# A change to a kernel

A Trainium2 kernel in Tile for eight cores. Each change is traced through the code before it is run; then its result is given, and at the end why.

## The inputs

From the reference program:

~~~python
D_MODEL = 2048
BATCH = 1
SEQ = 1024
DEPTH = 1
GRID_W = 64
CTX_LEN = 256
Q_BLOCK = 128
HEAD_DIM = 128
BRANCH_W = 512
N_BRANCHES = 4
MIX_W = N_BRANCHES * BRANCH_W
A_HEADS = 4
A_KV_HEADS = 2
B_HEADS = 4
NA_KH = 8
NA_KW = 16
C_HEADS = 4
C_KV_HEADS = 2
WINDOW = 128
D_HEADS = 4
MLA_KV_RANK = 512
MLA_NOPE = 128
MLA_ROPE = 64
MLA_V = 128
MLA_QK = MLA_NOPE + MLA_ROPE
ROPE_THETA = 10000.0
EPS = 1e-6
IN_SPLITS = (
    A_HEADS * HEAD_DIM, A_KV_HEADS * HEAD_DIM, A_KV_HEADS * HEAD_DIM, BRANCH_W,
    B_HEADS * HEAD_DIM, B_HEADS * HEAD_DIM, B_HEADS * HEAD_DIM, BRANCH_W,
    C_HEADS * HEAD_DIM, C_KV_HEADS * HEAD_DIM, C_KV_HEADS * HEAD_DIM, BRANCH_W,
    D_HEADS * MLA_QK, MLA_KV_RANK, MLA_ROPE, BRANCH_W,
)
IN_COLS = sum(IN_SPLITS)
kernel_name = 'hybrid_parallel_heads_flow_block'
_drawn_inputs = setup_float32
def setup_float32(seed: int = 0) -> dict:
    key = jax.random.key(0)
    ks = jax.random.split(key, 22)
    f32 = jnp.float32
    def normal(k, shape, scale=1.0):
        return scale * jax.random.normal(k, shape, f32)
    def gain(k, shape):
        return 1.0 + 0.05 * jax.random.normal(k, shape, f32)
    D = D_MODEL
    return {
        'x': normal(ks[0], (BATCH, SEQ, D)),
        'c': normal(ks[1], (BATCH, D)),
        'ctx': normal(ks[2], (BATCH, CTX_LEN, D)),
        'c_ctx': normal(ks[3], (D,)),
        'norm_g': gain(ks[4], (DEPTH, D)),
        'w_ada': normal(ks[5], (DEPTH, D, 3 * D), 0.5 * D ** -0.5),
        'b_ada': normal(ks[6], (DEPTH, 3 * D), 0.01),
        'w_in': normal(ks[7], (DEPTH, D, IN_COLS), D ** -0.5),
        'w_out': normal(ks[8], (DEPTH, MIX_W, D), MIX_W ** -0.5),
        'a_q_g': gain(ks[9], (DEPTH, HEAD_DIM)),
        'a_k_g': gain(ks[10], (DEPTH, HEAD_DIM)),
        'b_q_g': gain(ks[11], (DEPTH, HEAD_DIM)),
        'b_k_g': gain(ks[12], (DEPTH, HEAD_DIM)),
        'b_rpb': normal(ks[13], (DEPTH, B_HEADS, 2 * NA_KH - 1, 2 * NA_KW - 1), 0.1),
        'c_q_g': gain(ks[14], (DEPTH, HEAD_DIM)),
        'c_k_g': gain(ks[15], (DEPTH, HEAD_DIM)),
        'c_sink': normal(ks[16], (DEPTH, C_HEADS), 0.5),
        'd_q_g': gain(ks[17], (DEPTH, MLA_QK)),
        'd_k_g': gain(ks[18], (DEPTH, MLA_QK)),
        'd_kv_g': gain(ks[19], (DEPTH, MLA_KV_RANK)),
        'd_w_uk': normal(ks[20], (DEPTH, MLA_KV_RANK, D_HEADS * MLA_NOPE), MLA_KV_RANK ** -0.5),
        'd_w_uv': normal(ks[21], (DEPTH, MLA_KV_RANK, D_HEADS * MLA_V), MLA_KV_RANK ** -0.5),
    }
def setup_float32(seed=0):
    import zlib
    import numpy as np
    out = dict(_drawn_inputs(seed))
    spreads = {}
    factors = {'ctx': 5.967,
     'norm_g': 8.0,
     'b_ada': 8.0,
     'a_q_g': 8.0,
     'a_k_g': 8.0,
     'b_q_g': 8.0,
     'b_k_g': 8.0,
     'b_rpb': 8.0,
     'c_q_g': 8.0,
     'c_k_g': 8.0,
     'c_sink': 8.0,
     'd_q_g': 8.0,
     'd_k_g': 8.0,
     'd_kv_g': 8.0,
     'd_w_uk': 8.0}
    for name, (base, spread) in spreads.items():
        noise = np.random.default_rng([zlib.crc32(name.encode()), seed]).standard_normal(out[name].shape)
        drawn = base * np.exp(spread * noise) if base else spread * noise
        out[name] = __import__('jax').numpy.asarray(drawn.astype(out[name].dtype))
    for name, factor in factors.items():
        out[name] = (out[name] * factor).astype(out[name].dtype)
    return out
def setup_inputs():
    return {k: jnp.asarray(v).astype(jnp.bfloat16) for k, v in setup_float32(0).items()}
~~~

## The kernel

This version passes the check below. Parts that the changes do not touch are left out, as marked.

~~~python
import ml_dtypes
import numpy as np
from concourse import bass, mybir
from concourse.libnrt import PhysicalAddress, get_dma_mask_from_physical, logical_to_physical_core_id
BF = mybir.dt.bfloat16
FP = mybir.dt.float16
F32 = mybir.dt.float32
ACTF = mybir.ActivationFunctionType
ALU = mybir.AluOpType
AX = mybir.AxisListType
ds = bass.ds
EPS = 1e-6
# ... lines 13 to 15 left out
B_PAIRS = [(j, k) for j in range(4) for k in B_TILES[j]]
# ... lines 17 to 50 left out
        for i, dl in enumerate((-1, 1)):
# ... lines 52 to 55 left out
def kernel(tc, ins, outs):
    nc = tc.nc
    out = outs[0]
    V, S, T, G = nc.vector, nc.scalar, nc.tensor, nc.gpsimd
# ... lines 60 to 63 left out
    hp = (pid // 2) % 2
# ... lines 65 to 85 left out
    with P as P:
        def sb(shape, dt, name):
            return P.tile(shape, dt, name=name)
        mod = sb([128, 8, 8], F32, "mod")
# ... lines 90 to 92 left out
        sac = sb([128, 2, 3, 256], FP, "sac")
        ra = sb([128, 10, 256], FP, "ra")
        rc = sb([128, 7, 256], FP, "rc")
        sbb = sb([128, 5, 256], FP, "sbb")
# ... lines 97 to 101 left out
        epst = sb([128, 1], F32, "epst")
# ... lines 103 to 109 left out
        t2b = sb([128, 6, 128], BF, "t2b")
        snk = sb([128, 1], F32, "snk")
        mbt = sb([128, len(B_PAIRS), 128], BF, "mbt")
        mct = sb([128, 2, 128], BF, "mct")
        W1 = P.tile([128, 16, 512], BF, name="W1", tag="wb")
        def rsqrt(o, ss):
            S.activation(o, ss, ACTF.Sqrt, bias=epst[:, 0:1])
            V.reciprocal(o, o)
        right = tc.sbuf_pool(name="right", bufs=1, side="right")
        RP = right.__enter__()
        W3 = RP.tile([128, 16, 512], BF, name="W3", tag="wa3")
        hT = RP.tile([128, 16, 640], FP, name="hT")
# ... lines 122 to 127 left out
        hS = rt([128, 16, 256], FP, "hS")
        hD = rt([128, 16, 128], FP, "hD")
# ... lines 130 to 147 left out
        ) as cc, tc.manual_schedule(engines=engines):
# ... lines 149 to 177 left out
            with st_pool as SP, tc.psum_pool(name="ps_start", bufs=1) as PS:
# ... lines 179 to 238 left out
                def stats(t):
                    xn = SP.tile([128, 2048], FP, name="xn", bufs=3)
                    xns[t] = xn
                    S.activation(xn[:], xb[t][:], ACTF.Square, scale=2048.0 ** -0.5, accum_out=ssx[:, t:t + 1])
                    rsqrt(rsx[:, t:t + 1], ssx[:, t:t + 1])
                    V.tensor_scalar(xn[:], xb[t][:], rsx[:, t:t + 1], None, ALU.mult)
                def transp(t):
                    xn = xns[t]
                    for hf in range(2):
                        pt = PS.tile([128, 8, 128], FP, name="pt", tag="tr", bufs=3)
                        for k8 in range(8):
                            k = hf * 8 + k8
                            T.transpose(pt[:, k8, :], xn[:, k * 128:(k + 1) * 128], identf[:])
                        V.tensor_copy(hT[:, hf * 8:(hf + 1) * 8, t * 128:(t + 1) * 128], pt[:])
# ... lines 253 to 259 left out
                def gains(which):
                    for c0, c1 in which:
                        pg = PS.tile([128, 512], F32, name="pg", tag="tr", bufs=3)
                        T.matmul(pg[:, 0:c1 - c0], orow[:], row[:, c0:c1], start=True, stop=True)
                        if c0 == 0:
                            V.tensor_scalar(gq[:, 0:384], pg[:, 0:384], 128.0 ** -0.5, None, ALU.mult)
                            V.tensor_scalar(gq[:, 384:512], pg[:, 384:512], 192.0 ** -0.5, None, ALU.mult)
                        elif c0 == 512:
                            V.tensor_scalar(gq[:, 512:576], pg[:, 0:64], 192.0 ** -0.5, None, ALU.mult)
                            V.tensor_copy(grow[:, 576:960], pg[:, 64:448])
                        elif c0 == 960:
                            V.tensor_copy(grow[:, 960:1152], pg[:, 0:192])
                            V.tensor_copy(snk[:], pg[:, 192:193])
                        else:
                            V.tensor_copy(grow[:, c0:c1], pg[:, 0:c1 - c0])
                stats(4)
                transp(4)
                stats(0)
                transp(0)
                gains([(512, 960), (960, 1154)])
                for c4 in range(4):
                    ada(c4)
                smv = sm[:].rearrange("p (kk w) -> p kk w", kk=2)
                for kk in range(2):
                    V.tensor_scalar(smv[:, kk, 0:2], pa[2 + kk][:], b1[:, kk:kk + 1], ct[:, 32 + kk:33 + kk], ALU.add, ALU.mult)
                    last = V.tensor_scalar(smv[:, kk, 2:4], pa[kk][:], ct[:, 34 + kk:35 + kk], None, ALU.add)
                for c2 in range(2):
                    for i, off in enumerate((512, 4096, 768, 4352)):
                        load_w(W3[:, :, i * 128:(i + 1) * 128], j * 128 + off, 128, c2)
                bulk(out=uk[:, :, 0:128], in_=kp(ins["d_w_uk"][0][:, ds(h * 128, 128)]))
                bulk(out=uk[:, :, 128:256], in_=kp(ins["d_w_uv"][0][:, ds(h * 128, 128)]))
                for c2 in range(2):
                    for i, off in enumerate((0, 3584, 1536, 2048)):
                        load_w(W1[:, :, i * 128:(i + 1) * 128], h * 128 + off, 128, c2)
# ... lines 294 to 296 left out
                cc.remote_dma_broadcast_einops(mod[:], sm[:], remote_sem=s_mod, repeat="R p f -> S p R f")
                cc.wait_inc(s_mod, 16, acquire=[mod[:]])
                for i in range(2):
                    o = i * 128
                    G.tensor_tensor(t1k[:, :, o:o + 128], rk[:, :, 0:128], bc(gk[:, o:o + 128], 2), ALU.mult)
                    G.tensor_tensor(t2k[:, :, o:o + 64], rk[:, :, 128:192], bc(gk[:, o + 64:o + 128], 2), ALU.mult)
                    G.tensor_tensor(t2k[:, :, o + 64:o + 128], rk[:, :, 192:256], bc(gk[:, o:o + 64], 2), ALU.mult)
                G.tensor_tensor(t1r[:], rr[:, 0:64], gkd[:, 128:192], ALU.mult)
# ... lines 305 to 310 stand in the diff
                    G.tensor_tensor(t1q[:, :, o:o + 128], rq[:, :, 0:128], bc(gq[:, o:o + 128], 4), ALU.mult)
                    G.tensor_tensor(t2q[:, :, o:o + 64], rq[:, :, 128:192], bc(gq[:, o + 64:o + 128], 4), ALU.mult)
                    G.tensor_tensor(t2q[:, :, o + 64:o + 128], rq[:, :, 192:256], bc(gq[:, o:o + 64], 4), ALU.mult)
                G.tensor_copy(t1q[:, :, 256:512], bc(gq[:, 256:512], 4))
# ... lines 315 to 340 stand in the diff
            flip = rt([128, 128], BF, "flip")
            tall = rt([128, 1152], BF, "tall")
            tall2 = rt([128, 1152], BF, "tall2")
            nc.sync.dma_start(out=mct[:].rearrange("p a b -> p (a b)"), in_=mc_d[ds(u, 1), :, :].rearrange("a p f -> (a p) f"))
            nc.sync.dma_start(out=mbt[:].rearrange("p a b -> p (a b)"), in_=mb_d[ds(u, 1), :, :].rearrange("a p f -> (a p) f"))
            Wg = RP.tile([128, 16, 512], BF, name="Wg", tag="wa3")
            for c2 in range(2):
                for i, off in enumerate((1024, 4608, 6464, 3072)):
                    load_w(Wg[:, :, i * 128:(i + 1) * 128], h * 128 + off, 128, c2)
            mid = tc.sbuf_pool(name="mid", bufs=1)
# ... lines 351 to 355 left out
            sg = sb([128, 4, 512], BF, "sg")
# ... lines 357 to 359 left out
            vd = sb([128, 10, 128], BF, "vd")
            xr = sb([128, 4, 512], BF, "xr")
            for t in range(4):
                nc.sync.dma_start(out=xr[:, t, :], in_=ins["x"][0, ds(u * ((7 - 2 * t) * 128) + t * 128, 128), ds(h * 512, 512)])
            with tc.sbuf_pool(name="work", bufs=2) as WK, tc.psum_pool(name="ps_proj", bufs=1) as PS:
                def acc():
                    return PS.tile([128, 512], F32, name="acc", tag="acc", bufs=6)
                def trp():
                    return PS.tile([128, 1024], FP, name="trp", tag="trp", bufs=2)
                clock = [0.0]
                pending = []
                def tick(w):
                    clock[0] += w
                    while pending and pending[0][0] <= clock[0]:
                        pending.pop(0)[1]()
# ... lines 375 to 377 left out
                def group(items):
                    for c in range(2):
                        for ps, lhs, rhs, n in items:
# ... lines 381 to 394 stand in the diff
                                    ps[:, 0:nh * 128].rearrange("p (a b) -> p a b", b=128),
                                    r[:, 0:nh].unsqueeze(2).broadcast_to([128, nh, 128]), ALU.mult)
                def rope_heads(outap, n, t2, nh, hd):
                    half = hd // 2
                    v = WK.tile([128, 256], FP, name="ropev")
# ... lines 400 to 402 left out
                    V.tensor_tensor(v3[:, :, 0:half], n3[:, :, half:hd], t3[:, :, 0:half], ALU.mult)
                    V.tensor_tensor(v3[:, :, half:hd], n3[:, :, 0:half], t3[:, :, half:hd], ALU.mult)
                    V.tensor_tensor(outap, outap, v[:, 0:nh * hd], ALU.add)
                stages = []
                def lat(i):
                    st = {}
                    def mm():
                        st["ps"], st["pk"] = acc(), acc()
                        lhs = (lambda k: hD[:, k, :]) if i == 0 else (lambda k: hT[:, k, 512:640])
# ... lines 412 to 414 left out
                        return []
                    def vec():
                        ps, pk = st["ps"], st["pk"]
# ... lines 418 to 424 stand in the diff
                        sq2 = WK.tile([128, 64], F32, name="sq2")
                        S.activation(sq2[:], pk[:, 0:64], ACTF.Square, scale=192.0 ** -0.5,
                                     accum_out=sd[:, i, 576:578].bitcast(F32))
                        if i == 0:
                            kr = WK.tile([128, 64], FP, name="kr")
                            S.copy(kr[:], pk[:, 0:64])
                            V.tensor_tensor(sd[:, i, 512:576], kr[:], t1r[:], ALU.mult)
                            rope_heads(sd[:, i, 512:576], kr[:], t2r[:], 1, 64)
                        else:
                            V.tensor_tensor(sd[:, i, 512:576], pk[:, 0:64], gkd[:, 128:192], ALU.mult)
                        V.memset(sd[:, i, 578:580], 0.0)
                    def tr():
                        tp = trp()
                        for k in range(4):
                            T.transpose(tp[:, k * 128:(k + 1) * 128], st["n"][:, k * 128:(k + 1) * 128], identf[:])
                        V.tensor_copy(sd[:, i, 0:512], tp[:, 0:512])
                        if i == 0:
                            def mk_d(r):
                                res = []
                                for x in range(8):
                                    d = r ^ x
                                    if r < 2:
                                        res.append((d, sd_[:], rd_[:, 2 * r:2 * r + 2, :], s_d))
                                    else:
                                        res.append((d, sd_[:, 0, :], rd_[:, r + 2, :], s_d))
                                return res
                            send_arms(mk_d)
                            cc.wait_inc(s_d, 96, acquire=[rd_[:]])
                    return mm, vec, tr
                def kv(i):
                    st = {}
                    def mm():
                        st["ps"] = acc()
                        lhs = (lambda k: hT[:, k, 512:640]) if i == 0 else (lambda k: hS[:, k, (i - 1) * 128:i * 128])
                        return [(st["ps"][:], lhs, lambda k: W3[:, k, :], 512)]
# ... lines 460 to 467 stand in the diff
                        if i == 0:
                            V.tensor_tensor(kk_[:], n[:, 0:256], gk[:, 0:256], ALU.mult)
# ... lines 470 to 476 stand in the diff
                        for b in range(2):
                            T.transpose(tp[:, b * 128:(b + 1) * 128], st["kk"][:, b * 128:(b + 1) * 128], identf[:])
                        V.tensor_copy(sac[:, :, i, 0:128], tp[:, 0:256].rearrange("p (a b) -> p a b", b=128))
                        if i == 2:
                            send_arms(mk_ac)
                            cc.wait_inc(s_ac, 128, acquire=[ra[:], rc[:]])
                    return mm, vec, tr
                def mk_ac(r):
# ... lines 485 to 487 left out
                    for d in order:
                        if hps == 0:
                            res.append((d, sac[:, 0, :, :], ra[:, us * 3:us * 3 + 3, :], s_ac))
                        else:
                            res.append((d, sac[:, 0, 1:3, :], ra[:, 6 + us * 2:8 + us * 2, :], s_ac))
                        if d % 2 == us:
                            if hps == 0:
                                res.append((d, sac[:, 1, :, :], rc[:, 0:3, :], s_ac))
                            else:
                                res.append((d, sac[:, 1, 1:3, :], rc[:, 3:5, :], s_ac))
                        elif hps == 0:
                            res.append((d, sac[:, 1, 0, :], rc[:, 5, :], s_ac))
                        else:
                            res.append((d, sac[:, 1, 2, :], rc[:, 6, :], s_ac))
                    return res
                def q1(t):
                    st = {}
                    def mm():
                        st["ps"] = acc()
                        return [(st["ps"][:], lambda k: hT[:, k, t * 128:(t + 1) * 128], lambda k: W1[:, k, :], 512)]
# ... lines 508 to 515 stand in the diff
                        stt(V, kb[:], ps[:, 384:512], r[:, 3:4], gk[:, 256:384], ALU.mult, ALU.mult)
                        qq = WK.tile([128, 384], FP, name="qq", bufs=4)
                        V.tensor_tensor(qq[:], n[:], t1q[:, t, 0:384], ALU.mult)
                        rope_heads(qq[:, 0:256], n[:, 0:256], t2q[:, t, 0:256], 2, 128)
                        st["qq"], st["kb"] = qq, kb
                    def tr():
                        tp = trp()
                        for b in range(3):
                            T.transpose(tp[:, b * 128:(b + 1) * 128], st["qq"][:, b * 128:(b + 1) * 128], identf[:])
                        T.transpose(tp[:, 384:512], st["kb"][:], identf[:])
                        V.tensor_copy(qT[:, 0:3, t * 128:(t + 1) * 128], tp[:, 0:384].rearrange("p (a b) -> p a b", b=128))
                        S.copy(sbb[:, t, 0:128], tp[:, 384:512])
                    return mm, vec, tr
                def q2(t):
                    st = {}
                    def mm():
                        st["ps"] = acc()
                        return [(st["ps"][:, 0:320], lambda k: hT[:, k, t * 128:(t + 1) * 128], lambda k: W2[:, k, :], 320)]
                    def vec():
                        p2 = st["ps"]
# ... lines 536 to 545 stand in the diff
                        st["qq"] = qq
                    def tr():
                        tp = trp()
                        T.transpose(tp[:, 0:128], st["qq"][:, 0:128], identf[:])
                        T.transpose(tp[0:64, 128:256], st["qq"][:, 128:192], identf[:])
                        V.tensor_copy(qT[:, 3, t * 128:(t + 1) * 128], tp[:, 0:128])
                        S.copy(qTr[:, t * 128:(t + 1) * 128], tp[0:64, 128:256])
                    return mm, vec, tr
                def bctx():
                    st = {}
                    def mm():
                        st["pb"] = acc()
                        group([(st["pb"][:, 0:128], lambda k: hT[:, k, 512:640], lambda k: W1[:, k, 384:512], 128)])
                        group([(st["pb"][:, 128:256], lambda k: hT[:, k, 512:640], lambda k: W2[:, k, 192:320], 128)])
# ... lines 560 to 567 stand in the diff
                        st["kb"] = kb
                    def tr():
                        tp = trp()
                        T.transpose(tp[:, 0:128], st["kb"][:], identf[:])
                        V.tensor_copy(sbb[:, 4, 0:128], tp[:, 0:128])
                        send_arms(lambda r: [(r ^ 1, sbb[:, 2:5, :], rb[:], s_b)])
                        cc.wait_inc(s_b, 16, acquire=[rb[:]])
                    return mm, vec, tr
                def bias_loads():
                    def mm():
                        V.memset(spad[:], 0.0)
                        nc.gpsimd.dma_start(out=spad[2:17, 48:79], in_=ins["b_rpb"][0, ds(h, 1), :, :].rearrange("a r c -> (a r) c"))
                        nc.gpsimd.dma_start(out=flip[:], in_=flip_d[:, :])
                        nc.gpsimd.dma_start(out=scratch[:, :], in_=spad[:])
                        for qr in range(2):
                            src = bass.AP(tensor=scratch, offset=(1 - qr) * 128, ap=[[1, 64], [128, 18], [1, 64]])
                            nc.gpsimd.dma_start(out=tall[qr * 64:(qr + 1) * 64, :].rearrange("p (a b) -> p a b", b=64), in_=src)
                    return mm, (lambda: None), (lambda: None)
                def gate_ada():
                    st = {}
                    def mm():
                        pg = acc()
                        for i in range(2):
                            for k in range(16):
                                T.matmul(pg[:, i:i + 1], wag[:, k, i * 128:(i + 1) * 128], scT[:, 0, k:k + 1],
                                         start=(k == 0), stop=(k == 15))
                        st["pg"] = pg
                    def vec():
                        V.tensor_tensor(gown[:], st["pg"][:, 0:2], ct[:, 38:40], ALU.add)
                        send_arms(lambda r: [(r, gown[:], gall[:, r % 2, :], s_g), (r ^ 1, gown[:], gall[:, r % 2, :], s_g)])
                        cc.wait_inc(s_g, 32, acquire=[gall[:]])
                    return mm, vec, lambda: None
                def dkv(i):
                    st = {}
                    def mm():
# ... lines 603 to 608 left out
                    def vec():
                        ps = st["ps"]
                        ss = small()
                        sq3 = WK.tile([128, 192], F32, name="sq3")
# ... lines 613 to 629 stand in the diff
                            T.transpose(tp[:, q * 128:(q + 1) * 128], st["kx"][q][:, 0:128], identf[:])
                            T.transpose(tp[0:64, 256 + q * 128:384 + q * 128], st["kx"][q][:, 128:192], identf[:])
                        V.tensor_copy(kd[:, 2 * i:2 * i + 2, :], tp[:, 0:256].rearrange("p (a b) -> p a b", b=128))
                        S.copy(kdr[:, 2 * i:2 * i + 2, :], tp[0:64, 256:512].rearrange("p (a b) -> p a b", b=128))
                    return mm, vec, tr
                def mask_b():
                    def vec():
# ... lines 637 to 648 stand in the diff
                        dg = WK.tile([128, 4, 128], FP, name="dg", bufs=1)
                        for i in range(4):
                            V.tensor_scalar(dg[:, i, :], identf[:], gall[:, i // 2, i % 2:i % 2 + 1], None, ALU.mult)
                        ps = acc()
                        T.matmul(ps[:], ones[:], dg[:].rearrange("p a b -> p (a b)"), start=True, stop=True)
                        S.copy(gtb[:], ps[:])
                    return mm, (lambda: None), (lambda: None)
                def gate_early(i):
                    st = {}
                    def mm():
                        st["ps"] = acc()
                        return [(st["ps"][:], lambda k: Wg[:, k, i * 128:(i + 1) * 128], lambda k: hT[:, k, 0:512], 512)]
                    def vec():
                        th = WK.tile([128, 512], F32, name="thg", bufs=1)
                        S.activation(th[:], st["ps"][:], ACTF.Tanh, scale=0.5)
# ... lines 664 to 680 stand in the diff
        wo = P.tile([128, 16, 512], BF, name="wo", tag="wb")
        for q in range(4):
            nc.sync.dma_start(out=wo[:, q * 4:(q + 1) * 4, :], in_=kp(w_out[q * 512:(q + 1) * 512, ds(h * 512, 512)]))
        late = tc.sbuf_pool(name="late", bufs=1, side="right", reuse_waits="tile")
        LP = late.__enter__()
        ro = LP.tile([128, 4, 4, 4, 128], BF, name="ro")
        rf = LP.tile([128, 2, 4, 4, 512], BF, name="rf")
        with tc.collective(replica_groups=[list(range(8))], shared_outs=[ro[:], rf[:]], sems=9) as cc2, \
# ... lines 689 to 691 left out
            with tc.sbuf_pool(name="attn", bufs=2) as AT, tc.psum_pool(name="ps_attn", bufs=1) as PS:
                def bank(name, tag, dt=F32):
                    return PS.tile([128, 512 if dt is F32 else 1024], dt, name=name, tag=tag, bufs=1)
                nsnk = AT.tile([128, 1], F32, name="nsnk", bufs=1)
                V.tensor_scalar(nsnk[:], snk[:], -1.0, None, ALU.mult)
                own = {0: 1, 1: 2, 2: 3, 3: 4, 4: 6}
                bmap = {0: (sbb, 0), 1: (sbb, 1), 2: (sbb, 2), 3: (sbb, 3), 4: (rb, 1), 5: (rb, 0)}
                tiles_of = {}
                class Unit:
                    def __init__(self, slot, jq):
                        self.slot, self.jq = slot, jq
                        self.br = (0, 1, 3, 2)[slot]
                        q = slice(jq * 128, (jq + 1) * 128)
                        br = self.br
                        if slot == 0:
                            self.n = 1280
                            self.vt = lambda i: ra[:, i, 128:256].bitcast(BF)
                        elif slot == 2:
                            self.n = 1280
                            self.vt = lambda i: vd[:, i, :]
                        else:
                            if slot == 1:
                                self.blocks = [(rc, 0), (rc, 5)] + [(rc, own[kt]) for kt in C_TILES[jq]]
                                self.bias = [None, None] + [None if kt == jq else mct[:, 0 if kt < jq else 1, :] for kt in C_TILES[jq]]
                            else:
                                self.blocks = [(sbb, 4), (rb, 2)] + [bmap[kt] for kt in B_TILES[jq]]
                                self.bias = [None, None] + [mbt[:, B_PAIRS.index((jq, kt)), :] for kt in B_TILES[jq]]
                            self.n = len(self.blocks) * 128
                            self.vt = lambda i: self.blocks[i][0][:, self.blocks[i][1], 128:256].bitcast(BF)
# ... lines 721 to 723 left out
                    def scores(self):
                        jq, br = self.jq, self.br
# ... lines 726 to 729 left out
                        if self.slot in (0, 2):
                            for c0 in range(0, 10, 4):
                                c1 = min(c0 + 4, 10)
# ... lines 733 to 738 left out
                        else:
                            for c0 in range(0, self.nt, 4):
                                c1 = min(c0 + 4, self.nt)
# ... lines 742 to 781 left out
                    def values(self):
                        if self.slot == 0:
                            tiles_of[self.jq] = (bank("pv", "pv"), AT.tile([128, 512], FP, name="o16"), AT.tile([128, 4, 128], BF, name="ot"))
# ... lines 785 to 789 left out
                def gate(i):
                    st = {}
                    def part(a, b):
                        def f():
                            if a == 0:
                                st["ps"] = bank("pg", "po")
                            ps = st["ps"]
                            for k in range(a, b):
                                T.matmul(ps[:], Wg[:, k, i * 128:(i + 1) * 128], hT[:, k, 0:512], start=(k == 0), stop=(k == 15))
                            if b == 16:
                                th = AT.tile([128, 512], F32, name="thg")
                                S.activation(th[:], ps[:], ACTF.Tanh, scale=0.5)
                                stt(V, sg[:, i, :], th[:], 1.0, ps[:], ALU.add, ALU.mult)
                        return f
                    return [part(0, 8), part(8, 16)]
                def ship(jq, s0, s1, sem):
                    def f():
                        _, o16, ot = tiles_of[jq]
# ... lines 808 to 810 left out
                        stt(V, ot[:, s0:s1, :], tp[:, s0 * 128:s1 * 128].rearrange("p (a b) -> p a b", b=128), 0.5,
                            sg[:, s0:s1, jq * 128:(jq + 1) * 128], ALU.mult, ALU.mult)
                        def mk(r):
                            hs = r // 2
                            return [(d, ot[:, s0:s1, :], ro[:, jq, hs, s0:s1, :], sem) for d in (r, r ^ 2, r ^ 4, r ^ 6)]
                        send_arms(mk, cc=cc2)
                        cc2.wait_inc(sem, 48, acquire=[ro[:, jq, :, s0:s1, :]])
                    return f
                def project(t):
                    st = {}
                    def part(a, b):
                        def f():
                            if a == 0:
                                st["po"] = bank("po", "po")
                            po = st["po"]
                            for n in range(a, b):
                                s, hs = n // 4, n % 4
                                T.matmul(po[:], ro[:, t, hs, s, :], wo[:, FEAT[s] + hs, :], start=(n == 0), stop=(n == 15))
                            if b == 16:
                                tf = AT.tile([128, 512], F32, name="tf")
                                of = AT.tile([128, 512], BF, name="of")
                                V.tensor_tensor(tf[:], po[:], gtb[:], ALU.mult)
                                V.tensor_tensor(of[:], tf[:], xr[:, t, :], ALU.add)
                                send_arms(lambda r: [(0, of[:], rf[:, r % 2, t, r // 2, :], s_f[t])],
                                          after=lambda r: cc2.wait_inc(s_f[t], 96, acquire=[rf[:, :, t, :, :]]) if r == 0 else None, cc=cc2)
                                for us in range(2):
                                    gt = t if us == 0 else 7 - t
                                    nc.sync.dma_start(out=out[0, gt * 128:(gt + 1) * 128, :],
                                                      in_=rf[:, us, t, :, :].rearrange("p a b -> p (a b)"), cond=(pid == 0))
                        return f
# ... lines 841 to 846 stand in the diff
                    fill[2 * i - 3][0].append(b)
                for jq in range(3):
                    n = 4 * (jq + 1)
                    fill[n][1].append(ship(jq, 0, 4, s_o[jq]))
# ... lines 851 to 863 stand in the diff
                    if i + 2 < 16:
                        units[i + 2].scores()
                    for f in fill[i][0]:
                        f()
                    un.values()
                    if i + 2 < 16:
                        units[i + 2].softmax()
# ... lines 871 to 876 stand in the diff
        mid.__exit__(None, None, None)
        right.__exit__(None, None, None)
~~~

## The check

Each version is built for the chip and then run in the instruction-level simulator with its race detector on. The run must end, and the outputs must be finite and agree with the reference within bounds. A version can fail by a data race, a semaphore race, a deadlock, NaN or inf, wrong values, a read of memory that it has not written, or a refusal by the build. The simulator fills memory that was never written with NaN and refuses most reads of bytes that still belong to an earlier tile. Tile gives a tile its slot at its first write; tiles of one tag take their slots in the order in which the code first writes them, while other ready work may be reordered; a deadlock over slots is found when the kernel is built.

## Change 1, to the kernel above

~~~diff
--- before.py
+++ after.py
@@ -305,6 +305,26 @@
                 G.tensor_tensor(t2r[:, 0:32], rr[:, 64:96], gkd[:, 160:192], ALU.mult)
                 G.tensor_tensor(t2r[:, 32:64], rr[:, 96:128], gkd[:, 128:160], ALU.mult)
                 stats(1)
+                m = lambda k, w: mod[:, k // 2, (k % 2) * 4 + w:(k % 2) * 4 + w + 1]
+                def modulate(eng, k, c0, c1, a, b):
+                    if eng is S:
+                        S.activation(hT[:, k, c0:c1], hT[:, k, c0:c1], ACTF.Identity, bias=m(k, b), scale=m(k, a))
+                    else:
+                        V.tensor_scalar(hT[:, k, c0:c1], hT[:, k, c0:c1], m(k, a), m(k, b), ALU.mult, ALU.add)
+                stats(2)
+                transp(1)
+                stats(3)
+                transp(2)
+                for k in range(16):
+                    modulate(S if k % 3 == 2 else V, k, 512, 640, 1, 3)
+                transp(3)
+                for k in range(16):
+                    modulate(S if k % 3 == 2 else V, k, 0, 512, 0, 2)
+                    if k % 4 == 3:
+                        k0 = k - 3
+                        V.tensor_copy(hD[:, k0:k0 + 4, :], hT[:, k0:k0 + 4, ds(h * 128, 128)])
+                for c4 in range(4):
+                    G.tensor_copy(hS[:, c4 * 4:(c4 + 1) * 4, :], hT[:, c4 * 4:(c4 + 1) * 4, ds(hp * 256, 256)])
                 gains([(0, 512), (1154, 1666)])
                 for i in range(2):
                     o = i * 128
@@ -315,26 +335,6 @@
                 G.tensor_tensor(t1q[:, :, 512:576], rq[:, :, 256:320], bc(gq[:, 512:576], 4), ALU.mult)
                 G.tensor_tensor(t2q[:, :, 256:288], rq[:, :, 320:352], bc(gq[:, 544:576], 4), ALU.mult)
                 G.tensor_tensor(t2q[:, :, 288:320], rq[:, :, 352:384], bc(gq[:, 512:544], 4), ALU.mult)
-                m = lambda k, w: mod[:, k // 2, (k % 2) * 4 + w:(k % 2) * 4 + w + 1]
-                def modulate(eng, k, c0, c1, a, b):
-                    if eng is S:
-                        S.activation(hT[:, k, c0:c1], hT[:, k, c0:c1], ACTF.Identity, bias=m(k, b), scale=m(k, a))
-                    else:
-                        V.tensor_scalar(hT[:, k, c0:c1], hT[:, k, c0:c1], m(k, a), m(k, b), ALU.mult, ALU.add)
-                transp(1)
-                stats(2)
-                transp(2)
-                stats(3)
-                for k in range(16):
-                    modulate(S if k % 3 == 2 else V, k, 512, 640, 1, 3)
-                transp(3)
-                for k in range(16):
-                    modulate(S if k % 3 == 2 else V, k, 0, 512, 0, 2)
-                    if k % 4 == 3:
-                        k0 = k - 3
-                        V.tensor_copy(hD[:, k0:k0 + 4, :], hT[:, k0:k0 + 4, ds(h * 128, 128)])
-                for c4 in range(4):
-                    G.tensor_copy(hS[:, c4 * 4:(c4 + 1) * 4, :], hT[:, c4 * 4:(c4 + 1) * 4, ds(hp * 256, 256)])
             wag = rt([128, 16, 256], BF, "wag", "wa4")
             bulk(out=wag[:], in_=kp(w_ada[:, ds(pid * 256 + 4096, 256)]))
             spad = rt([24, 128], BF, "spad")
@@ -381,14 +381,19 @@
                             for k in range(c * 8, c * 8 + 8):
                                 mm_(ps, lhs(k), rhs(k), n / 512, start=(k == 0), stop=(k == 15))
                 def small(name="ss"):
-                    return WK.tile([128, 8], F32, name=name, bufs=4)
+                    return WK.tile([128, 8], F32, name=name, bufs=8)
                 def sumsq(ps, n, ss):
                     sq = WK.tile([128, 512], F32, name="sq")
                     S.activation(sq[:, 0:n * 128], ps[:, 0:n * 128], ACTF.Square, scale=128.0 ** -0.5)
+                    yield
                     V.tensor_reduce(ss[:, 0:n], sq[:, 0:n * 128].rearrange("p (a b) -> p a b", b=128), AX.X, ALU.add)
+                    yield
                 def rstd_of(ss, n):
                     r = small("rstd")
-                    rsqrt(r[:, 0:n], ss)
+                    S.activation(r[:, 0:n], ss, ACTF.Sqrt, bias=epst[:, 0:1])
+                    yield
+                    V.reciprocal(r[:, 0:n], r[:, 0:n])
+                    yield
                     return r
                 def scale_heads(n, ps, r, nh):
                     V.tensor_tensor(n[:, 0:nh * 128].rearrange("p (a b) -> p a b", b=128),
@@ -418,7 +423,8 @@
                         sq = WK.tile([128, 512], F32, name="sq")
                         ss = small()
                         S.activation(sq[:], ps[:], ACTF.Square, scale=512.0 ** -0.5, accum_out=ss[:, 0:1])
-                        r = rstd_of(ss[:, 0:1], 1)
+                        yield
+                        r = yield from rstd_of(ss[:, 0:1], 1)
                         n = WK.tile([128, 512], FP, name="n")
                         stt(V, n[:], ps[:], r[:, 0:1], gkv, ALU.mult, ALU.mult)
                         st["n"] = n
@@ -460,8 +466,9 @@
                     def vec():
                         ps = st["ps"]
                         ss = small()
-                        sumsq(ps, 2, ss)
-                        r = rstd_of(ss[:, 0:2], 2)
+                        S.copy(sac[:, :, i, 128:256].bitcast(BF), ps[:, 256:512].rearrange("p (a b) -> p a b", b=128))
+                        yield from sumsq(ps, 2, ss)
+                        r = yield from rstd_of(ss[:, 0:2], 2)
                         n = WK.tile([128, 512], FP, name="n")
                         scale_heads(n, ps, r, 2)
                         kk_ = WK.tile([128, 256], FP, name="kk_", bufs=3)
@@ -470,7 +477,6 @@
                         else:
                             V.tensor_tensor(kk_[:], n[:, 0:256], t1k[:, i - 1, :], ALU.mult)
                             rope_heads(kk_[:], n[:, 0:256], t2k[:, i - 1, :], 2, 128)
-                        S.copy(sac[:, :, i, 128:256].bitcast(BF), ps[:, 256:512].rearrange("p (a b) -> p a b", b=128))
                         st["kk"] = kk_
                     def tr():
                         tp = trp()
@@ -508,8 +514,8 @@
                     def vec():
                         ps = st["ps"]
                         ss = small()
-                        sumsq(ps, 4, ss)
-                        r = rstd_of(ss[:, 0:4], 4)
+                        yield from sumsq(ps, 4, ss)
+                        r = yield from rstd_of(ss[:, 0:4], 4)
                         n = WK.tile([128, 384], FP, name="nq")
                         scale_heads(n, ps, r, 3)
                         kb = WK.tile([128, 128], FP, name="kb", bufs=4)
@@ -536,10 +542,12 @@
                         ss = small()
                         sq3 = WK.tile([128, 192], F32, name="sq3")
                         S.activation(sq3[:], p2[:, 0:192], ACTF.Square, scale=192.0 ** -0.5, accum_out=ss[:, 0:1])
-                        r = rstd_of(ss[:, 0:1], 1)
+                        S.copy(sbb[:, t, 128:256].bitcast(BF), p2[:, 192:320])
+                        yield
+                        r = yield from rstd_of(ss[:, 0:1], 1)
                         n = WK.tile([128, 192], FP, name="nd")
                         S.mul(n[:], p2[:, 0:192], r[:, 0:1])
-                        S.copy(sbb[:, t, 128:256].bitcast(BF), p2[:, 192:320])
+                        yield
                         qq = WK.tile([128, 192], FP, name="qd", bufs=4)
                         V.tensor_tensor(qq[:], n[:], t1q[:, t, 384:576], ALU.mult)
                         rope_heads(qq[:, 128:192], n[:, 128:192], t2q[:, t, 256:320], 1, 64)
@@ -560,8 +568,8 @@
                     def vec():
                         pb = st["pb"]
                         ss = small()
-                        sumsq(pb, 1, ss)
-                        r = rstd_of(ss[:, 0:1], 1)
+                        yield from sumsq(pb, 1, ss)
+                        r = yield from rstd_of(ss[:, 0:1], 1)
                         kb = WK.tile([128, 128], FP, name="kb", bufs=4)
                         stt(V, kb[:], pb[:, 0:128], r[:, 0:1], gk[:, 256:384], ALU.mult, ALU.mult)
                         S.copy(sbb[:, 4, 128:256].bitcast(BF), pb[:, 128:256])
@@ -613,17 +621,19 @@
                         for q in range(2):
                             S.activation(sq3[:, 0:128], ps[:, q * 256:q * 256 + 128], ACTF.Square, scale=192.0 ** -0.5,
                                          accum_out=ss[:, q:q + 1])
+                        S.copy(vd[:, 2 * i:2 * i + 2, :], ps[:].rearrange("p (a b) -> p a b", b=256)[:, :, 128:256])
+                        yield
                         ss2 = small("ss2")
                         V.tensor_tensor(ss2[:, 0:2].unsqueeze(2), ss[:, 0:2].unsqueeze(2),
                                         rd[:, 2 * i:2 * i + 2, 576:578].bitcast(F32), ALU.add)
-                        r = rstd_of(ss2[:, 0:2], 2)
+                        yield
+                        r = yield from rstd_of(ss2[:, 0:2], 2)
                         st["kx"] = []
                         for q in range(2):
                             kx = WK.tile([128, 192], FP, name="kx", bufs=10)
                             stt(V, kx[:, 0:128], ps[:, q * 256:q * 256 + 128], r[:, q:q + 1], gkd[:, 0:128], ALU.mult, ALU.mult)
                             V.tensor_scalar(kx[:, 128:192], rd[:, 2 * i + q, 512:576], r[:, q:q + 1], None, ALU.mult)
                             st["kx"].append(kx)
-                        S.copy(vd[:, 2 * i:2 * i + 2, :], ps[:].rearrange("p (a b) -> p a b", b=256)[:, :, 128:256])
                     def tr():
                         tp = trp()
                         for q in range(2):
@@ -637,12 +647,12 @@
                         for c3 in range(3):
                             pt = acc()
                             T.matmul(pt[:, 0:384], flip[:], tall[:, c3 * 384:(c3 + 1) * 384], start=True, stop=True)
-                            V.tensor_copy(tall2[:, c3 * 384:(c3 + 1) * 384], pt[:, 0:384])
+                            S.copy(tall2[:, c3 * 384:(c3 + 1) * 384], pt[:, 0:384])
                         for dl in range(-2, 4):
                             off = (8 + 2 * dl) * 64 - u * (4 * dl * 64) if dl >= 0 else (8 + 2 * dl) * 64 + u * (-4 * dl * 64)
-                            V.tensor_copy(t2b[:, dl + 2, :], tall2[:, ds(off, 128)])
+                            G.tensor_copy(t2b[:, dl + 2, :], tall2[:, ds(off, 128)])
                         for i, (jq, kt) in enumerate(B_PAIRS):
-                            V.tensor_tensor(mbt[:, i, :], mbt[:, i, :], t2b[:, kt - jq + 2, :], ALU.add)
+                            G.tensor_tensor(mbt[:, i, :], mbt[:, i, :], t2b[:, kt - jq + 2, :], ALU.add)
                     return (lambda: None), vec, (lambda: None)
                 def gate_rows():
                     def mm():
@@ -664,17 +674,26 @@
                         stt(V, sg[:, i, :], th[:], 1.0, st["ps"][:], ALU.add, ALU.mult)
                     return mm, vec, None
                 stages = [[lat(1)], [lat(0)], [kv(0), kv(1), kv(2)], [q1(0), q1(1)], [q1(2), q1(3)], [bias_loads()],
-                          [dkv(0), dkv(1), dkv(2)], [gate_ada()], [q2(0), q2(1)], [dkv(3), dkv(4)], [q2(2), q2(3)], [mask_b()],
-                          [gate_rows(), bctx()], [gate_early(0)], [gate_early(1)]]
+                          [dkv(0), dkv(1), dkv(2)], [gate_ada()], [q2(0), q2(1)], [dkv(3), dkv(4)], [bctx()], [q2(2), q2(3)],
+                          [gate_rows()], [mask_b()], [gate_early(1)]]
                 for st in stages:
                     items = []
                     for mm, vec, tr in st:
                         items += mm() or []
                     group(items)
+                    runs = [g for g in (vec() for mm, vec, tr in st) if g is not None]
+                    while runs:
+                        live = []
+                        for g in runs:
+                            try:
+                                next(g)
+                                live.append(g)
+                            except StopIteration:
+                                pass
+                        runs = live
                     for x, (mm, vec, tr) in enumerate(st):
-                        vec()
                         if tr:
-                            pending.append((clock[0] + 15 + 6 * x, tr))
+                            pending.append((clock[0] + 16 + 3 * x, tr))
                 for _, tr in pending:
                     tr()
         inner.__exit__(None, None, None)
@@ -841,6 +860,7 @@
                     return part
                 units = [Unit(slot, jq) for jq in range(4) for slot in range(4)]
                 fill = {i: ([], []) for i in range(17)}
+                ga, gb = gate(0)
                 for i in (2, 3):
                     a, b = gate(i)
                     fill[2 * i - 4][0].append(a)
@@ -851,13 +871,18 @@
                     part = project(jq)
                     fill[n + 2][0].append(part(0, 6))
                     fill[n + 2][1].append(part(6, 10))
-                    fill[n + 3][0].append(part(10, 16))
+                    if jq < 2:
+                        fill[n + 3][0].append(part(10, 16))
+                    else:
+                        rest = part(10, 16)
                 last = project(3)
                 fill[15][0].append(ship(3, 0, 3, s_o[3]))
                 units[0].scores()
                 units[0].softmax()
                 units[1].scores()
                 units[1].softmax()
+                ga()
+                gb()
                 for i, un in enumerate(units):
                     un.transposes()
                     un.denominator()
@@ -871,6 +896,7 @@
                     for f in fill[i][1]:
                         f()
                 ship(3, 3, 4, s_o[4])()
+                rest()
                 last(0, 12)()
                 last(12, 16)()
         late.__exit__(None, None, None)
~~~

### Trace

1. The diff, in order.
- Start: `m` and `modulate`, `transp(1..3)`, `stats(2)`, `stats(3)`, and the `hD` and `hS` copies move ahead of `gains([(0, 512), (1154, 1666)])` and the `t1q`/`t2q` work. Tags: `xn` (3), `tr` (3).
- `small` goes from 4 to 8 bufs. `sumsq` and `rstd_of` become generators.
- `lat`, `kv`, `q1`, `q2`, `bctx` and `dkv` bodies gain yields. The `S.copy` evacuations in `kv`, `q2` and `dkv` move earlier.
- `mask_b`: the PSUM copy goes to S, the `t2b`/`mbt` work to G.
- Stages: `bctx` moves ahead of `[q2(2), q2(3)]`, `mask_b` goes after `gate_rows`, `gate_early(0)` is dropped. Delays become `16 + 3 * x`.
- Attention: `gate(0)` runs before the loop. The last part of `project(2)` becomes `rest`, run after the final `ship`.

2. Start: is an `xn` slot reused too soon? First writes go 4, 0, 1, 2, 3 into slots 0, 1, 2, 0, 1. `stats(2)` needs `transp(4)` done and `stats(3)` needs `transp(0)` done. Both precede in the text, so no slot waits on later work.

3. Does `modulate` or `hS` use bytes not yet written? Columns 512:640 come from `transp(4)`, and 0:512 from `transp(0..3)`, the last issued just before the second loop. `mod` is acquired by `cc.wait_inc(s_mod, 16, acquire=[mod[:]])` earlier. Columns 0:512 of `gq` are filled by the `(0, 512)` gains and columns 512:576 by the earlier `(512, 960)` gains, and both still precede `t1q`. This closes.

4. Do three interleaved `kv` generators starve `sq`, which has the default two bufs? Round one on S writes sq0, sq1, sq2. The third write needs the V reduce of sq0 complete, and that reduce needs only the first S write. V does not wait on S's third write, so no cycle forms. `n` is written and consumed inside one segment. The two `lat` tiles of that tag are held until their `tr`, emitted during following groups and before `kv`'s `vec`. `kk_` has three for three.

5. Other counts: `qq` 4 of 4, `qd` 4 of 4, `kx` 10 of 10. `kb` has five uses in four slots, the fifth after `q1(0)`'s `tr`. `ss` peaks at three per stage out of eight. `sq3` is only written, by S in order. `acc` holds at most three per stage out of six. The growth from `small` is 4 × 32 bytes for each of three names, which is small.

6. `mask_b` operands: S reads `pt` in PSUM and writes SBUF. G then touches `tall2`, `t2b` and `mbt`, all SBUF tiles. The Trainium skill on PSUM bars GpSimd from PSUM, and no PSUM operand is given to G. G also has runtime offsets in `hS`. This closes.

7. `bctx`: who writes what its `tr` sends? The line is `send_arms(lambda r: [(r ^ 1, sbb[:, 2:5, :], rb[:], s_b)])`, blocks 2, 3 and 4, all 256 columns.
- Columns 0:128 of blocks 2 and 3 come from `q1(2)` and `q1(3)`: `S.copy(sbb[:, t, 0:128], tp[:, 384:512])`.
- Columns 128:256 of blocks 2 and 3 come from `q2(2)` and `q2(3)`: `S.copy(sbb[:, t, 128:256].bitcast(BF), p2[:, 192:320])`.
- Block 4 comes from `bctx` itself.
Formerly `bctx` stood after `[q2(2), q2(3)]` and `[mask_b()]`, so both `q2` writers were in the text first. Now the stage list reads `[bctx()], [q2(2), q2(3)]`.

8. Does the delay of the `tr` restore the order? Let C be the clock after the `bctx` stage. Its entry is `(C + 16, tr)`. The next stage runs `group(items)` with two items of width 320, each matmul given weight `n / 512` = 0.625. There are 2 × 16 = 32 matmuls, so the group advances 20.
- First trip: C + 0.625, nothing due.
- The entries ahead in the list are `dkv(3)` and `dkv(4)`, due 16 and 19 after the earlier clock. The `bctx` group advances 2 × 16 × 0.25 = 8, so they fall due at C + 8 and C + 11 and leave first.
- Matmul 26: C + 16.25, and `pending.pop(0)[1]()` runs `bctx`'s `tr`.
- Last trip: C + 20.
Only after `group(items)` returns does `vec()` create the `q2` generators, whose first segments emit the copies into `sbb[:, 2, 128:256]` and `sbb[:, 3, 128:256]`. The body of `mm_` is left out; the weight it is handed and `tick(w)` give this count.

9. Could dependency tracking still make the send wait for those copies? The send is traced first and the copies second. The copies are later writes to bytes already read, so they are ordered behind the read, not ahead of it. Nothing printed writes columns 128:256 of blocks 2 and 3 earlier. `sbb` is a fresh tile of the kernel-long pool `P`, with no tag sharing on the printed lines, so the bytes count as never written rather than as another tile's.

10. Where do these bytes go? `rb` blocks 0 and 1 receive them on the partner core. `bmap` has `4: (rb, 1), 5: (rb, 0)`, and `vt` reads columns 128:256 as BF for the values. A B unit whose `B_TILES[jq]` holds 4 or 5 multiplies weights by those values. NaN times any weight is NaN, even zero. The semaphore count still reaches 16, so the run does not stop here.

11. Attention: `ga` and `gb` use tag `po` before any other user, and `sg[:, 0, :]` is complete before the first `ship` at fill 4. `project(2)` opens `po` at unit 14 and closes it in `rest`, ahead of `last(0, 12)`. The two last ships now run while `po` is open; the bank tag of `ship`'s `tp` is left out, so nothing is concluded there.

12. Weighing: the early send of `sbb[:, 2:5, :]` follows from the stage order and the 16-against-20 tick count on every schedule. The slot and bank questions either closed or rest on unseen lines. Since never-written memory holds NaN and is not refused as another tile's data, the expected first sign is NaN on the way through `rb`, with a report of an unwritten read as the nearest alternative.

Verdict before the run: it produces NaN or inf (chance of passing: 6 in 100).

### Result

The version read memory that it had not written, or went out of bounds.

~~~text
concourse.bass_interp.WorkerFailure: Worker process crashed during simulation: 5 (exit code 1), 7 (exit code 1), 8 (exit code 1)
Worker 5 raised RuntimeError: Attempt to read data for sbuf tensor sbb_111 (id: 13) accessed memory that's partially uninitialized
(The other workers' errors are in this exception's `raised`, and on stderr.)
~~~

## Trying a fix

Steps 7 and 8 found this fault: worker 5's partially uninitialized read of `sbb_111` is the send of `sbb[:, 2:5, :]`, traced before `q2(2)` and `q2(3)` write columns 128:256 of blocks 2 and 3. Moving `[bctx()]` behind that stage restores both writers' order.

~~~diff
--- before.py
+++ after.py
@@ -675,5 +675,5 @@
                     return mm, vec, None
                 stages = [[lat(1)], [lat(0)], [kv(0), kv(1), kv(2)], [q1(0), q1(1)], [q1(2), q1(3)], [bias_loads()],
-                          [dkv(0), dkv(1), dkv(2)], [gate_ada()], [q2(0), q2(1)], [dkv(3), dkv(4)], [bctx()], [q2(2), q2(3)],
+                          [dkv(0), dkv(1), dkv(2)], [gate_ada()], [q2(0), q2(1)], [dkv(3), dkv(4)], [q2(2), q2(3)], [bctx()],
                           [gate_rows()], [mask_b()], [gate_early(1)]]
                 for st in stages:
~~~

Both `q2` copies are now traced before `bctx` queues its `tr`, so the send waits for them whatever the clock says. The `q1` transposes leave the list first. `kb` still takes its fifth tile after the `tr` of `q1(0)`, and no count or tile size changes. The remaining risk is a second fault in the attention reordering or the generators, which the early stop may have hidden; the traced checks of both found none. Chance of passing: 86 in 100.

The patched version passed the check.

The pass confirms that the move cures the fault: the send now follows every writer of its slice. The patched version was not run on a chip. It gives up `bctx`'s place ahead of `q2(2)` and `q2(3)`. Sending at the end of `q2(3)`'s `tr` would keep that place. The forecast's "the traced checks of both found none" overlooks that step 11 concluded nothing on the tag of `ship`'s `tp`.

## Why change 1 failed

The deciding rule is Tile's: dependencies follow traced order, so a later write cannot feed an earlier read. `acquire=[rb[:]]` holds later accesses of `rb`, not the send's read of `sbb`. Before change 1, `[gate_rows(), bctx()]` stood after both `q2` stages, which protected the send.

By the code a chip would be harmed too (not run): stale value columns reach the partner's `rb`, and nothing resends them. That they enter the output rests on the left-out `B_TILES` holding 4 or 5.

The trace in hindsight. The deciding steps 7 and 8 hold, but the forecast symptom did not: the trace expected NaN first, and the simulator refused the source read.

Step 10 is false in "so the run does not stop here": it stops at the send's read of `sbb`. Step 12 is false in "the expected first sign is NaN on the way through `rb`", and so is the verdict's "it produces NaN or inf".

Step 8 leaned on the left-out `mm_`, and its list of entries ahead on the left-out `mm` of `dkv`: the entry of `q2(1)` may stand there too, but falls due no later than C + 11, so the send's place does not change. Step 11 left the tag of `ship`'s `tp` open. The patched version keeps change 1's attention order and passes, so the simulator finds no fault there. No second fault showed.

To carry over. When a stage with a deferred send is moved earlier, list every writer of each column in the sent slice and check, by the stage order or else with the tick arithmetic, that each is emitted before the send. Where bytes of the SBUF source of a `remote_dma` were not written before the send, expect the simulator to refuse it at the send itself, before any NaN can travel.
